# A change to a kernel

A Trainium2 kernel in raw Bass. Each change is traced through the code before it is run; then its result is given, and at the end why.

## The inputs

From the reference program:

~~~python
D_MODEL = 1024
BATCH = 1
SEQ = 256
DEPTH = 2
CHUNK = 64
Q_BLOCK = 128
N_A_LAYERS = DEPTH // 2
N_B_LAYERS = DEPTH - N_A_LAYERS
SSM_GROUP = 16
SSM_GROUPS = D_MODEL // SSM_GROUP
SSM_STATE = 64
DT_MIN = 0.001
DT_MAX = 0.1
N_HEADS = 16
QK_NOPE_DIM = 64
QK_ROPE_DIM = 32
V_HEAD_DIM = 64
Q_LORA_RANK = 256
KV_LORA_RANK = 256
ROPE_THETA = 10000.0
ATTN_SCALE = 1.0 / math.sqrt(QK_NOPE_DIM + QK_ROPE_DIM)
D_FF = ((8 * D_MODEL + 3 * 256 - 1) // (3 * 256)) * 256
EPS = 1e-6
HEAD_DIM = 64
MEM_LEN = 256
MEM_HEADS = 4
MEM_W = MEM_HEADS * HEAD_DIM
MIX_W = D_MODEL
BR_W = MIX_W - MEM_W
A_HEADS = BR_W // HEAD_DIM
B_HEADS = BR_W // (2 * HEAD_DIM)
LORA_W = 64
LORA_A = 64
N_A = DEPTH // 2
N_B = DEPTH - N_A
A_SHIFT = 3 * BR_W + LORA_W + LORA_A
A_IN = A_SHIFT + BR_W + 2 * MEM_W
B_IN = 2 * BR_W + 2 * MEM_W
NORM_EPS = 1e-6
LNX_EPS = 64e-5
_drawn_inputs = setup_inputs
def setup_inputs(seed=0):
    out = dict(first_inputs(seed))
    for name, value in second_inputs(seed + 1).items():
        if name != "x":
            out[name + "_2"] = value
    return out
def setup_inputs(seed=0):
    import zlib
    import numpy as np
    out = dict(_drawn_inputs(seed))
    spreads = {}
    factors = {'norm1_g': 7.839,
     'norm2_g': 2.709,
     's5_lam_re': 200.0,
     's5_b_glu': 8.0,
     'kv_ada_b': 3.423,
     'kv_norm_g': 8.0,
     'kv_a_norm_g': 8.0,
     'k_nope_norm_g': 8.0,
     'k_rope_norm_g': 8.0,
     'mla_q_norm_g': 8.0,
     'mla_q_nope_norm_g': 8.0,
     'mla_q_rope_norm_g': 8.0,
     'mem_norm_2': 8.0,
     'a_lnx_b_2': 22.008,
     'b_lam_k1_2': 25.53,
     'post_norm_2': 2.799,
     'a_w2_2': 8.0,
     'a_a0_2': 8.0,
     'a_a2_2': 3.308,
     'a_k_k_2': 8.0,
     'a_k_a_2': 8.0,
     'a_r_k_2': 2.908,
     'a_lnx_w_2': 8.0,
     'kv_norm_2': 8.0,
     'b_lam_q2_2': 2.921,
     'b_lam_k2_2': 32.109,
     'b_subln_2': 22.161}
    for name, (base, spread) in spreads.items():
        noise = np.random.default_rng([zlib.crc32(name.encode()), seed]).standard_normal(out[name].shape)
        drawn = base * np.exp(spread * noise) if base else spread * noise
        out[name] = __import__('jax').numpy.asarray(drawn.astype(out[name].dtype))
    for name, factor in factors.items():
        out[name] = (out[name] * factor).astype(out[name].dtype)
    return out
~~~

## The kernel

This version passes the check below. Parts that the changes do not touch are left out, as marked.

~~~python
from contextlib import ExitStack
import math
import numpy as np
import concourse.bass as bass
from concourse import mybir
F32 = mybir.dt.float32
I32 = mybir.dt.int32
ALU = mybir.AluOpType
ACT = mybir.ActivationFunctionType
AX_X = mybir.AxisListType.X
P = 128
T = 256
D = 1024
KC = D // P
# ... lines 15 to 30 left out
MW = 256
BR = 768
# ... lines 33 to 36 left out
HB = 6
# ... lines 38 to 41 left out
LAM_INIT = 0.8 - 0.6 * math.exp(-0.3)
SLOTS = 6
LAG = 3
RING = 4
# ... lines 46 to 102 left out
    bias = np.zeros((P, HB, 2, T), np.float32)
# ... lines 104 to 108 left out
    at, cols = {}, 0
# ... lines 110 to 136 left out
def blocks_kernel(nc, a, constants, out):
    ctx = ExitStack()
    with ctx:
# ... lines 140 to 144 left out
        ada = sb("ada", 7 * 16)
        c_act = sb("c_act", KC)
        gains = sb("gains", 8 * KC)
# ... lines 148 to 150 left out
        stat = sb("stat", 4 * T)
# ... lines 152 to 155 left out
        eps_column = sb("eps_column", 1)[:, :]
        psum = ctx.enter_context(nc.psum_tensor("psum", [P, 8, 512], F32))
        sems = {}
        def done(name):
            if name not in sems:
                sems[name] = ctx.enter_context(nc.semaphore(name))
            return sems[name]
# ... lines 163 to 170 left out
        use = {}
# ... lines 172 to 175 left out
            def step(self):
                self.n += 1
                self.last = (done(self.name), self.n)
                return done(self.name), 1
            def signals(self, name):
                made[name] = made.get(name, 0) + 1
                self.last = (done(name), made[name])
                return done(name), 1
            def empties(self, key):
                b, n = use[key]
                self.last = (emptied[b], n)
                return emptied[b], 1
        def next_bank(key, pool="a"):
            b = POOLS[pool][turns[pool] % len(POOLS[pool])]
            turns[pool] += 1
            n = bank_uses[b]
            bank_uses[b] += 1
            use[key] = (b, n + 1)
            return emptied[b], n
        def fills(key):
            return filled[use[key][0]], 1
        def filled_at(key):
            b, n = use[key]
            return filled[b], n
        def emptied_at(key):
            b, n = use[key]
            return emptied[b], n
        def bank_of(key):
            return psum[:, use[key][0], :]
# ... lines 205 to 209 left out
        ident, ones, half = con("ident"), con("ones"), con("half")
        VEC_AT, VEC_N = vector_rows()
        VEC_LOADS = [sum(x[0] == i for x in VEC_AT.values()) for i in range(3)]
        def col(name, j):
            i, r, _ = VEC_AT[name]
            return vec[:, i * P + r + j:i * P + r + j + 1]
        def cols(name, j, k):
            i, r, _ = VEC_AT[name]
            return vec[:, i * P + r + j:i * P + r + j + k]
# ... lines 219 to 223 left out
        rstd = stat[:, 2 * T:3 * T]
        xT3 = xT[:, :].rearrange("p (k t) -> p k t", t=T)
        hT3 = hT[:, :].rearrange("p (k t) -> p k t", t=T)
        sq3 = sq[:, :].rearrange("p (k t) -> p k t", t=T)
# ... lines 228 to 273 left out
        row_late = rows[:, :]
# ... lines 275 to 313 left out
        m1 = Carver(2 * (2 * T + 2 * MW))
# ... lines 315 to 321 stand in the diff
        krope_tok = m1(2 * DR).rearrange("p (b n) -> p b n", n=DR)
        k_tok1, q_tok1 = [m1(2 * H1 * DQK).rearrange("p (b h n) -> p b h n", b=2, n=DQK) for _ in range(2)]
        v1 = m1(2 * D).rearrange("p (b n) -> p b n", n=D)
# ... lines 325 to 332 left out
        pos_i = m1(2)
        pos_f = m1(2)
# ... lines 335 to 342 left out
        memT = aring[:, 2 * D:4 * D].rearrange("p (k t) -> p k t", t=T)
        mem_sq = acc[:, :].rearrange("p (k t) -> p k t", t=T)
        memn = [mem_sq, aring[:, 0:2 * D].rearrange("p (k t) -> p k t", t=T)]
        k_mem = [e2(2 * T).rearrange("p (m t) -> p m t", t=T) for _ in range(2)]
        v_mem = [e2(2 * MW).rearrange("p (b n) -> p b n", n=MW) for _ in range(2)]
# ... lines 348 to 386 left out
        yP = sq3
        out_sq = [ar7.rearrange("p x i t -> p (x i t)")[:, 0:KC * T].rearrange("p (k t) -> p k t", t=T)]
# ... lines 389 to 399 left out
        both = f2(SLOTS * 2 * T).rearrange("p (s c t) -> p s c t", c=2, t=T)
# ... lines 401 to 437 left out
        HEAD_LAG = 2
# ... lines 439 to 442 left out
        def in_columns(name, w, n_cols, order=None):
# ... lines 444 to 483 left out
        order = list(range(2 * RING))
        uses = [[] for _ in places]
        place, turn, before = [], [], []
        for i, (_, _, key) in enumerate(weights):
# ... lines 488 to 504 left out
        def _(eng):
            pe = Program("tensor")
            def mm(dst, w, x, first=True, last=True):
                return eng.matmul(dst, w, x, start=first, stop=last)
            def panel():
                i = taken[0]
                taken[0] += 1
                return slot(i), (panel_landed[place[i]], 16 * turn[i])
# ... lines 513 to 542 left out
            def keep_warm(n, pool="a"):
                b = POOLS[pool][turns[pool] % len(POOLS[pool])]
                eng.wait_ge(emptied[b], bank_uses[b])
                for _ in range(n):
                    mm(psum[:, b, 0:T], ones, const_sb[:, 0:T])
# ... lines 548 to 565 left out
            def row_columns(blk, row, pool):
                eng.wait_ge(*emptied_at(("row", blk)))
                eng.wait_ge(*next_bank(("ada", blk), pool))
                ps = bank_of(("ada", blk)).rearrange("p (x n) -> p x n", n=P)
                for x in range(4):
                    last = eng.transpose(ps[:, x, :], row[:, x * P:(x + 1) * P], ident)
                last.then_inc(*fills(("ada", blk)))
            def ada_rows(blk, pool="a"):
                eng.wait_ge(done("ada_used"), KC * (blk - EARLY // KC + 1))
                eng.wait_ge(*next_bank(("row", blk), pool))
                ps = bank_of(("row", blk))
                for x in range(4):
                    last = mm(ps[32 * x:32 * x + 32, :], ones[:, 0:32], acc[:, x * 512:(x + 1) * 512])
                last.then_inc(*fills(("row", blk)))
# ... lines 580 to 696 left out
            def own_inputs(kh, r):
                eng.wait_ge(*next_bank(("y5", kh, r), "b"))
                for x in range(4):
                    for k4 in range(4):
                        g = 32 * kh + 8 * k4 + 2 * x + r
                        eng.matmul(y5_at(kh, r, k4, x), U[:, g, :], toep4[:, :, g, :], start=x == 0, stop=False,
                                   skip_group_check=True)
# ... lines 704 to 764 left out
            def mean_square(key, chunks, src, sig, count, pool="a"):
                eng.wait_ge(*next_bank(key, pool))
                ps = bank_of(key)
                for k in range(chunks):
# ... lines 769 to 781 stand in the diff
                    m = min(256, n_cols - 256 * i)
                    w, landed = panel()
                    eng.wait_ge(*landed)
                    key = (*name, i) if isinstance(name, tuple) else (name, i)
                    eng.wait_ge(*next_bank(key, pool))
                    ps = bank_of(key).rearrange("p (m t) -> p m t", t=T)
                    for j in range(m // P):
                        for k in range(chunks):
                            if ready and i == order[0] and j == 0:
                                eng.wait_ge(done(ready[0]), ready[1] + k + 1)
# ... lines 792 to 804 stand in the diff
                                              hid[:, 2 * j + kk, :], start=(j == 0 and kk == 0 and c % 2 == 0),
                                              stop=(j == NDN - 1 and kk == 1), skip_group_check=True)
                            if j == NDN - 1 and kk == 1 and c % 2:
                                last.then_inc(*fills(("dn", l, c // 2)))
                    if j < NDN - 1:
                        last.then_inc(*pe.signals("down_used"))
                for j in range(NDN):
                    g, landed = panel()
                    eng.wait_ge(*landed)
                    u, landed = panel()
                    eng.wait_ge(*landed)
                    if j == 0:
                        eng.wait_ge(done("raw_shift"), l + 1)
                        for key, w in ((("gate0", l), g), (("gu", l, 0), u)):
                            eng.wait_ge(*next_bank(key))
                            ps = bank_of(key)
                            for k in range(KC):
# ... lines 822 to 830 stand in the diff
                            continue
                        eng.wait_ge(*next_bank(("gu", l, c)))
                        ps = bank_of(("gu", l, c)).rearrange("p (m t) -> p m t", t=T)
                        for i, w in enumerate((g, u)):
# ... lines 835 to 875 left out
            def ada_beside(j):
                if j in (2, 4, 7):
                    ada_rows({2: 3, 4: 4, 7: 5}[j])
                if j in (3, 5, 8):
# ... lines 880 to 886 stand in the diff
                    for b in range(2):
# ... lines 888 to 907 stand in the diff
            eng.wait_ge(*landed)
            for b in range(2):
                ps = bank_of(("kva", b))
                for k in range(KC):
                    if b == 0:
                        eng.wait_ge(done("h_ready"), KC + k + 1)
                    mm(ps[:, 0:RKV], hT3[:, k, b * P:(b + 1) * P], w[:, k, :], k == 0, k == KC - 1)
            w, landed = panel()
            eng.wait_ge(*landed)
            for b in range(2):
                ps = bank_of(("kva", b))
# ... lines 919 to 924 stand in the diff
                eng.wait_ge(*next_bank(("cqt", b)))
                ps = bank_of(("cqt", b))
                for k in range(KC):
                    if b == 0:
# ... lines 929 to 936 stand in the diff
                eng.wait_ge(*next_bank(name, "b"))
                ps = bank_of(name).rearrange("p (k b t) -> p k b t", k=2, b=2)
                for b in range(2):
                    eng.wait_ge(*emptied_at((src, b)))
                    for k in range(2):
                        last = eng.transpose(ps[:, k, b, :], latent_tok[i][:, b, k * P:(k + 1) * P], ident)
                last.then_inc(*fills(name))
            eng.wait_ge(*emptied_at("ckvT"))
            for name, x, width, pool in (("kv", latent[0], 4 * P, "a"), ("q1", latent[1], 4 * DQK, "b")):
                if name == "q1":
                    eng.wait_ge(*emptied_at("cqT"))
                for hh in range(2):
                    w, landed = panel()
# ... lines 950 to 960 left out
            vw, landed = panel()
# ... lines 962 to 1017 left out
            w, landed = panel()
            eng.wait_ge(*landed)
            eng.wait_ge(*next_bank(("a_in", A_ORDER[0])))
            ps = bank_of(("a_in", A_ORDER[0])).rearrange("p (m t) -> p m t", t=T)
            for j in range(2):
                for k in range(KC):
# ... lines 1024 to 1031 stand in the diff
            eng.wait_ge(done("tanh_ready"), 1)
            for i in range(NBR // 2):
                if i == NBR // 2 - 1:
                    project("a_in", hT3, A_IN, order=A_ORDER[4:5])
# ... lines 1036 to 1196 left out
            for i in range(4):
# ... lines 1198 to 1201 left out
                for j in range(2):
                    for k in range(KC) if i > 1 else range(NBR):
                        if i == 0 and j == 0:
                            eng.wait_ge(done("mixed"), KC - NBR + k + 1)
                        last = eng.matmul(ps[:, j, :], out0[i][0][:, k, j * P:(j + 1) * P], mixT[0][:, k, :],
# ... lines 1207 to 1217 stand in the diff
                eng.wait_ge(*landed)
                eng.wait_ge(*next_bank(("v_sh", i)))
# ... lines 1220 to 1373 left out
        def _(eng):
            v = Program("vector")
            V = nc.vector
            def tt(dst, x, y, op):
                return V.tensor_tensor(dst, x, y, op)
            def ts(dst, x, s1, s2, op0, op1=ALU.bypass):
                return V.tensor_scalar(dst, x, s1, s2, op0, op1)
            def stt(dst, x, s, y, op0, op1):
                return V.scalar_tensor_tensor(dst, x, s, y, op0, op1)
# ... lines 1383 to 1397 left out
            def ada_bias(blk):
                to = ADA_ORDER[blk]
                name, at = ("ada_b", 16 * to) if to < 6 else ("kv_ada_b", 0)
                dst, bias = ada[:, to * 16:to * 16 + 16], cols(name, at, 16)
                if blk < EARLY // KC:
                    eng.wait_ge(*emptied_at(("ada", blk)))
                    tt(dst, dst, bias, ALU.add).then_inc(*v.step())
                else:
                    eng.wait_ge(*filled_at(("ada", blk)))
                    tt(dst.rearrange("p (y x) -> p y x", x=4), ada_picked(blk), bias.rearrange("p (y x) -> p y x", x=4),
                       ALU.add).then_inc(*v.empties(("ada", blk)))
            def modulation(slot, layer, which, gain):
                g = gains[:, slot * KC:(slot + 1) * KC]
# ... lines 1411 to 1420 stand in the diff
                V.memset(toep[0:P - P5 * (t + 1), t, :], 0.0).then_inc(*v.signals("toeplitz_clear"))
# ... lines 1422 to 1615 left out
            for i in range(4):
                eng.wait_ge(*emptied_at(("glu", i)))
                for m in range(2):
                    k = 2 * i + m
                    tt(sq3[:, k, :], sq3[:, k, :], hT3[:, k, :], ALU.mult).then_inc(*v.step())
# ... lines 1621 to 1638 stand in the diff
                tt(stat[:, 0:T], bank_of(("gu", l, 0))[:, 0:T], rstd, ALU.mult).then_inc(*v.step())
                eng.wait_ge(*v.last)
                eng.wait_ge(done("silu_ready"), l * NGU + 1)
                stt(hid[:, 0, :], stat[:, 0:T], columns[:, 1:2], hid[:, 0, :], ALU.add, ALU.mult)\
# ... lines 1643 to 1659 left out
            def attend(at, steps=None):
                for u in steps or range(at.n + LAG + 1):
# ... lines 1662 to 1666 left out
                    if 1 <= u <= at.n:
                        w = u - 1
                        eng.wait_ge(*emptied_at(("s", at.name, w)))
                        V.reciprocal(at.soft[:, 2, w:w + 1], at.soft[:, 1, w:w + 1]).then_inc(*v.step())
                        eng.wait_ge(*v.last)
                        x = at.pslots[:, w % SLOTS, 0:at.keys(w)]
                        ts(x, x, at.soft[:, 2, w:w + 1], None, ALU.mult).then_inc(*v.signals("prob_" + at.name))
                    if u > LAG:
                        w = u - LAG - 1
                        eng.wait_ge(*filled_at(("o", at.name, w)))
# ... lines 1677 to 1701 stand in the diff
            ang = [angle[:, i, :, :] for i in range(3)]
            eng.wait_ge(*v.last)
            ts(ang[1], ang[0], 1.0 / TWO_PI, ROUND, ALU.mult, ALU.add).then_inc(*v.step())
            eng.wait_ge(*v.last)
            ts(ang[1], ang[1], -ROUND, None, ALU.add).then_inc(*v.step())
            for part in (PI2_A, PI2_B, PI2_C):
                eng.wait_ge(*v.last)
                stt(ang[0], ang[1], -part, ang[0], ALU.mult, ALU.add).then_inc(*v.step())
            eng.wait_ge(*v.last)
            ts(ang[0], ang[0], math.pi * (1 - 1e-7), -math.pi * (1 - 1e-7), ALU.min, ALU.max).then_inc(*v.step())
            eng.wait_ge(*v.last)
            ts(ang[1], ang[0], math.pi / 2, None, ALU.add).then_inc(*v.step())
            eng.wait_ge(*v.last)
            ts(ang[2], ang[1], math.pi, -TWO_PI, ALU.is_gt, ALU.mult).then_inc(*v.step())
            eng.wait_ge(*v.last)
            tt(ang[1], ang[1], ang[2], ALU.add).then_inc(*v.step())
# ... lines 1718 to 1723 stand in the diff
                ts(latent_ss[:, 1, x], latent_ss[:, 0, x], 1.0 / n, EPS, ALU.mult, ALU.add)\
# ... lines 1725 to 1733 stand in the diff
                for i in range(2):
                    f = angle[:, i, b, :].unsqueeze(1).unsqueeze(1).to_broadcast([P, n, 2, DR // 2])
# ... lines 1736 to 1798 left out
            for t in range(H1 + HEAD_LAG + 1):
# ... lines 1800 to 1813 left out
                if t > HEAD_LAG and (t - HEAD_LAG - 1) % 2:
                    pair = (t - HEAD_LAG - 1) // 2
                    eng.wait_ge(*filled_at(("o1", pair)))
                    V.tensor_copy(o1[:, pair, :], bank_of(("o1", pair))[:, 0:T]).then_inc(*v.empties(("o1", pair)))
            g = modulation(0, 1, 4, cols("norm2_g", KC, KC))
            V.tensor_copy(raw_h[:, :, T], ada_cols(1, 3)).then_inc(*v.signals("raw_shift"))
            for c in range(KC):
                eng.wait_ge(*filled_at(("wo1", c // 2)))
                ps = bank_of(("wo1", c // 2)).rearrange("p (m t) -> p m t", t=T)
                stt(xT3[:, c, :], ps[:, c % 2, :], ada_cols(1, 2)[:, c:c + 1], xT3[:, c, :], ALU.mult, ALU.add)\
                    .then_inc(*(v.empties(("wo1", c // 2)) if c % 2 else v.step()))
# ... lines 1825 to 1842 stand in the diff
            eng.wait_ge(*filled_at(("a_in", A_ORDER[0])))
            tt(a9, bank_of(("a_in", A_ORDER[0])).rearrange("p (m t) -> p m t", t=T),
               rstd.unsqueeze(1).to_broadcast([P, 2, T]), ALU.mult).then_inc(*v.empties(("a_in", A_ORDER[0])))
            shifts = [0]
            def add_shifted(panels):
                for i in panels:
                    key, pos = ("a_in", i), A_ORDER.index(i)
# ... lines 1850 to 1924 left out
            for l in range(1, 6):
                for g in range(NU // 8):
                    us = slice(8 * g, 8 * g + 8)
                    pair = [(key, x) for key, x in (("lx", x7), ("ly", y7)) if not (key == "lx" and l == 5)]
# ... lines 1929 to 1979 left out
            ts(stat[h12, 0:T], bank_of("var7")[h12, 0:T], 1.0 / HD, LNX_EPS, ALU.mult, ALU.add).then_inc(*v.empties("var7"))
            eng.wait_ge(done("y7_root"), 1)
            V.reciprocal(rstd[h12], stat[h12, T:2 * T]).then_inc(*v.signals("y7_rstd"))
            for i in range(3):
# ... lines 1984 to 1987 left out
                tt(yc7[:, two, :], yc7[:, two, :], kk_gain[:, two, :], ALU.mult).then_inc(*v.step())
# ... lines 1989 to 2009 stand in the diff
                eng.wait_ge(*filled_at(("k_sh", i)))
                ps = bank_of(("k_sh", i)).rearrange("p (m t) -> p m t", t=T)
                tt(kT[:, 2 * i:2 * i + 2, :], ps, rstd.unsqueeze(1).to_broadcast([P, 2, T]), ALU.mult)\
                    .then_inc(*v.empties(("k_sh", i)))
            scale_chunks(hT3, cols("pre_norm_2", KC, KC), "h_scaled")
            minus_lam = columns2[:, 36:37]
            eng.wait_ge(*emptied_at("lam2"))
            stt(minus_lam, columns2[:, 34:35], -1.0, columns2[:, 35:36], ALU.mult, ALU.add).then_inc(*v.step())
            eng.wait_ge(*v.last)
            ts(minus_lam, minus_lam, -LAM_INIT, None, ALU.add).then_inc(*v.step())
# ... lines 2020 to 2085 left out
        def _(eng):
            s = Program("scalar")
            def act(dst, x, f, **k):
                return eng.activation(dst, x, f, **k)
# ... lines 2090 to 2228 left out
            def squares(r):
                for pair in range(4):
                    if r >= len(UPDATES):
                        eng.wait_ge(done("post_added"), KC * (r - len(UPDATES)) + 2 * (pair + 1))
                    else:
                        key = UPDATES[r]
                        eng.wait_ge(*emptied_at((*key, pair)))
                    if r == 2:
                        act(raw_h[:, 2 * pair, 0:T], xT3[:, 2 * pair, :], ACT.Identity,
                            scale=gains[:, 2 * pair:2 * pair + 1]).then_inc(*s.signals("raw_ready0"))
                    if r == 3:
                        act(raw_a[:, 2 * pair, :], xT3[:, 2 * pair, :], ACT.Identity,
                            scale=cols("pre_norm_2", 0, KC)[:, 2 * pair:2 * pair + 1]).then_inc(*s.signals("raw_ready0"))
                    act(sq[:, pair * 2 * T:(pair + 1) * 2 * T], xT[:, pair * 2 * T:(pair + 1) * 2 * T], ACT.Square)\
                        .then_inc(*s.signals("squares"))
            def root(key):
# ... lines 2245 to 2250 stand in the diff
                    act(dst[:, k, :], dst[:, k, :], ACT.Identity, bias=ada_cols(layer, which)[:, k:k + 1])\
                        .then_inc(*s.signals("h_ready"))
            def swiglu(l, extra=lambda c: None):
                eng.wait_ge(*emptied_at(("gate0", l)))
                act(hid[:, 0, :], hid[:, 0, :], ACT.Silu, bias=gains[:, 7 * KC:7 * KC + 1])\
# ... lines 2256 to 2262 left out
            def attend(at, steps=None):
                for u in steps or range(at.n + LAG):
                    if u < at.n:
# ... lines 2266 to 2269 left out
                        act(at.pslots[:, u % SLOTS, 0:at.keys(u)], bank_of(key)[:, 0:at.keys(u)], ACT.Exp,
                            bias=at.soft[:, 0, u:u + 1], accum_out=at.soft[:, 1, u:u + 1]).then_inc(*s.empties(key))
                    if LAG <= u < at.n + LAG:
                        w = u - LAG
                        eng.wait_ge(*filled_at(("pt", at.name, w)))
                        ps = bank_of(("pt", at.name, w))
                        if w >= 4:
# ... lines 2277 to 2290 stand in the diff
            for m, names in enumerate((("k_nope_norm_g", "k_rope_norm_g"), ("mla_q_nope_norm_g", "mla_q_rope_norm_g"))):
# ... lines 2292 to 2307 stand in the diff
            eng.wait_ge(done("latent_mean"), 3)
            act(latent_ss[:, 2, :], latent_ss[:, 1, :], ACT.Sqrt).then_inc(*s.signals("latent_root"))
            eng.wait_ge(done("latent_rstd"), 1)
            for b in range(2):
                ps = bank_of(("kva", b))
                act(latent_tok[0][:, b, :], ps[:, 0:RKV], ACT.Identity, scale=latent_ss[:, 0, b:b + 1])\
                    .then_inc(*s.step())
                act(krope_tok[:, b, :], ps[:, RKV:RKV + DR], ACT.Identity, scale=latent_ss[:, 0, 2 + b:3 + b])\
                    .then_inc(*s.empties(("kva", b)))
# ... lines 2317 to 2323 stand in the diff
                for dst, key, scale in ((k_mem[l], ("k_mem", l, 0), HD ** -0.5), (v_mem[l], ("v_mem", l, 0), 1.0)):
                    eng.wait_ge(*filled_at(key))
                    act(flat(dst), bank_of(key), ACT.Copy, scale=scale).then_inc(*s.empties(key))
            memory_kv(0)
            for i, (key, gain) in enumerate((("ckvT", "kv_a_norm_g"), ("cqT", "mla_q_norm_g"))):
# ... lines 2329 to 2474 left out
            act(stat[0:2 * NBR, T:2 * T], stat[0:2 * NBR, 0:T], ACT.Sqrt).then_inc(*s.signals("y7_root"))
            def output(l):
                for i in range(4):
                    key = ("out", l, i)
                    eng.wait_ge(*filled_at(key))
# ... lines 2480 to 2490 stand in the diff
                act(sq[:, two], xT[:, two], ACT.Square).then_inc(*s.signals("squares"))
            eng.dma_start(alibi, constants[:, CONST_ALIBI:].rearrange("p (h b t) -> p h b t", b=2, t=T))\
               .then_inc(done("alibi_landed"), 16)
            eng.dma_start(post_gain, a["post_norm_2"][1].partition_broadcast(P)).then_inc(done("post_gain_landed"), 16)
            root(("ms", 5))
            eng.wait_ge(*filled_at(("k_sh", 2)))
            act(flat(kT[:, 4:6, :]), bank_of(("k_sh", 2)), ACT.Copy).then_inc(*s.empties(("k_sh", 2)))
# ... lines 2498 to 2609 left out
~~~

## The check

Each version is built for the chip and then run in the instruction-level simulator with its race detector on. The run must end, and the outputs must be finite and agree with the reference within bounds. A version can fail by a data race, a semaphore race, a deadlock, NaN or inf, wrong values, a read of memory that it has not written, or a refusal by the build. The simulator fills memory that was never written with NaN and refuses most reads of bytes that still belong to an earlier tile.

## Change 1, to the kernel above

~~~diff
--- before.py
+++ after.py
@@ -315,7 +315,11 @@
         h2 = m1(KC * T).rearrange("p (k t) -> p k t", t=T)
         raw_h = carve(m1.o - KC * T, KC * (T + 1)).rearrange("p (k t) -> p k t", t=T + 1)
         raw_a = aring[:, 0:KC * T].rearrange("p (k t) -> p k t", t=T)
-        sq_half = [stat[:, 0:T], stat[:, 3 * T:4 * T]]
+        pair_sum = stat[:, :].rearrange("p (m t) -> p m t", t=T)[:, 0:4:3, :]
+        square_sum = stat[:, 0:T]
+        root_cols, rstd_cols = stat[:, T:T + 2], stat[:, T + 4:T + 6]
+        SUMS = [("ms", 1), ("ms", 2), ("ms", 3), ("ms", 4), ("ms_out", 0), ("ms", 5)]
+        COLUMN_NORMS = [("ms", 1), ("ms", 2), ("ms_out", 0)]
         a9 = stat[:, 0:2 * T].rearrange("p (m t) -> p m t", t=T)
         latent = [m1(2 * T).rearrange("p (k t) -> p k t", t=T) for _ in range(2)]
         latent_tok = [m1(2 * RKV).rearrange("p (b n) -> p b n", n=RKV) for _ in range(2)]
@@ -769,13 +773,25 @@
                     eng.wait_ge(done(sig), count(k))
                     last = mm(ps[:, 0:T], ones, src[:, k, :], k == 0, k == chunks - 1)
                 last.then_inc(*fills(key))
-            def mean_halves(key, n):
+            def mean_of_sum(key):
                 eng.wait_ge(*next_bank(key))
+                eng.wait_ge(done("square_sums"), SUMS.index(key) + 1)
+                mm(bank_of(key)[:, 0:T], ones, square_sum).then_inc(*fills(key))
+            def mean_columns(key, direct=(), pool="a"):
+                eng.wait_ge(*next_bank(key, pool))
                 ps = bank_of(key)
-                for h in range(2):
-                    eng.wait_ge(done("square_halves"), 2 * n + h + 1)
-                    last = mm(ps[:, 0:T], ones, sq_half[h], h == 0, h == 1)
+                for x, (sig, n, src) in enumerate((*direct, ("square_sums", SUMS.index(key) + 1, square_sum))):
+                    eng.wait_ge(done(sig), n)
+                    for b in range(2):
+                        last = eng.matmul(ps[:, b:b + 1], src[:, b * P:(b + 1) * P], ones[:, 0:1],
+                                          start=x == 0 and b == 0, stop=x == len(direct), skip_group_check=True)
                 last.then_inc(*fills(key))
+            def spread_rstd(key):
+                eng.wait_ge(done("rstd_columns"), COLUMN_NORMS.index(key) + 1)
+                ps = bank_of(key)
+                for b in range(2):
+                    last = mm(ps[:, T + b * P:T + (b + 1) * P], rstd_cols[:, b:b + 1].to_broadcast([P, P]), ident)
+                last.then_inc(*pe.signals("rstd_spread"))
             def project(name, x, n_cols, chunks=KC, ready=None, pool="a", order=None):
                 order = order or range((n_cols + 255) // 256)
                 for i in order:
@@ -792,13 +808,15 @@
                             last = mm(ps[:, j, :], w[:, k, j * P:(j + 1) * P], x[:, k, :], k == 0, k == chunks - 1)
                     last.then_inc(*fills(key))
             def swiglu(l, h_base, extra):
-                for i in range(4):
-                    eng.wait_ge(*next_bank(("dn", l, i), "b"))
+                dn_free = [next_bank(("dn", l, i), "b") for i in range(4)]
                 dn = [bank_of(("dn", l, i)).rearrange("p (m t) -> p m t", t=T) for i in range(4)]
                 def down(j):
                     w, landed = panel()
                     eng.wait_ge(*landed)
                     for kk in range(2):
+                        if j == 0 and kk == 0:
+                            for i in range(4):
+                                eng.wait_ge(*dn_free[i])
                         eng.wait_ge(*emptied_at(("gu", l, 2 * j + kk)))
                         for c in range(KC):
                             last = eng.matmul(dn[c // 2][:, c % 2, :], w[:, kk, c * P:(c + 1) * P],
@@ -822,9 +840,13 @@
                                 if w is g:
                                     eng.wait_ge(done(f"raw_ready{k % 2}"), KC // 2 * l + k // 2 + 1)
                                 last = mm(ps[:, 0:T + 1], w[:, k, 0:P], raw_h[:, k, :], k == 0, k == KC - 1)
+                                if w is u and l == 0 and k == 1:
+                                    mean_columns(("ms", 1))
+                                if w is u and l == 0 and k == 3:
+                                    spread_rstd(("ms", 1))
                             last.then_inc(*fills(key))
-                            if w is g:
-                                mean_halves(("ms", 1 + 2 * l), l)
+                            if w is g and l:
+                                mean_of_sum(("ms", 3))
                     for m in range(2):
                         c = 2 * j + m
                         if c == 0:
@@ -880,7 +902,7 @@
                     row_columns({3: 3, 5: 4, 8: 5}[j], row_late, "a")
             swiglu(0, 0, ada_beside)
             eng.wait_ge(done("mem_landed"), 16)
-            for i in range(4):
+            def memory_columns(i):
                 eng.wait_ge(*next_bank(("memT", i)))
                 ps = bank_of(("memT", i)).rearrange("p (k b t) -> p k b t", k=2, b=2)
                 for k in range(2):
@@ -888,20 +910,22 @@
                         last = eng.transpose(ps[:, k, b, :], mem_nat[:, b, (2 * i + k) * P:(2 * i + k + 1) * P], ident)
                 last.then_inc(*fills(("memT", i)))
             def memory_kv(l):
-                project(("k_mem", l), memn[l], MW, ready=("memn_ready", KC * l))
+                project(("k_mem", l), memn[l], MW, ready=("memn_ready", KC * l), pool="b")
                 w, landed = panel()
                 eng.wait_ge(*landed)
-                eng.wait_ge(*next_bank(("v_mem", l, 0)))
+                eng.wait_ge(*next_bank(("v_mem", l, 0), "b"))
                 ps = bank_of(("v_mem", l, 0)).rearrange("p (b n) -> p b n", n=MW)
                 for b in range(2):
                     for k in range(KC):
                         last = mm(ps[:, b, :], memn[l][:, k, b * P:(b + 1) * P], w[:, k, :], k == 0, k == KC - 1)
                 last.then_inc(*fills(("v_mem", l, 0)))
-            keep_warm(2)
-            mean_square(("ms", 2), KC, sq3, "squares", lambda k: 4 * 1 + k // 2 + 1)
-            ada_rows(6)
-            row_columns(6, row_late, "a")
-            keep_warm(2)
+            memory_columns(0)
+            memory_columns(1)
+            mean_columns(("ms", 2), [("squares", 4 + k // 2 + 1, sq3[:, k, :]) for k in range(4, KC)], "b")
+            memory_columns(2)
+            spread_rstd(("ms", 2))
+            memory_columns(3)
+            ada_rows(6, "b")
             for b in range(2):
                 eng.wait_ge(*next_bank(("kva", b)))
             w, landed = panel()
@@ -919,6 +943,8 @@
                 for k in range(KC):
                     last = mm(ps[:, RKV:RKV + DR], hT3[:, k, b * P:(b + 1) * P], w[:, k, :], k == 0, k == KC - 1)
                 last.then_inc(*fills(("kva", b)))
+            row_columns(6, row_late, "b")
+            mean_square("ms_mem", KC, mem_sq, "mem_squares", lambda k: 1, "b")
             w, landed = panel()
             eng.wait_ge(*landed)
             for b in range(2):
@@ -929,8 +955,6 @@
                         eng.wait_ge(done("h_ready"), 2 * KC + k + 1)
                     last = mm(ps[:, 0:RQ], h2[:, k, b * P:(b + 1) * P], w[:, k, :], k == 0, k == KC - 1)
                 last.then_inc(*fills(("cqt", b)))
-            mean_square("ms_mem", KC, mem_sq, "mem_squares", lambda k: 1, "b")
-            keep_warm(6)
             for i, (name, src) in enumerate((("ckvT", "kva"), ("cqT", "cqt"))):
                 if i == 0:
                     memory_kv(0)
@@ -1024,8 +1048,8 @@
                     if j == 0:
                         eng.wait_ge(done(f"raw_ready{k % 2}"), KC + k // 2 + 1)
                     last = mm(ps[:, j, :], w[:, k, j * P:(j + 1) * P], raw_a[:, k, :], k == 0, k == KC - 1)
-                if j == 0:
-                    mean_halves(("ms", 4), 2)
+                    if j == 1 and k == 2:
+                        mean_of_sum(("ms", 4))
             last.then_inc(*fills(("a_in", A_ORDER[0])))
             project("a_in", hT3, A_IN, ready=("h_scaled", 4 * KC), order=A_ORDER[1:4])
             eng.wait_ge(done("w2_landed"), 32)
@@ -1207,11 +1231,24 @@
                                           start=(i > 1 and j == 0 and k == 0), stop=(k == (KC if i > 1 else NBR) - 1),
                                           skip_group_check=True)
                 last.then_inc(*fills(("out", 0, i)))
-            mean_square(("ms_out", 0), KC, out_sq[0], "out_squares", lambda k: k // 2 + 1)
-            keep_warm(8)
-            project("k_sh", hT3, BR, ready=("raw_kv", 0), order=[0])
-            mean_halves(("ms", 5), 3)
-            project("k_sh", hT3, BR, order=[1])
+            mean_columns(("ms_out", 0), [("out_squares", 4, out_sq[0][:, k, :]) for k in (6, 7)])
+            keep_warm(1)
+            spread_rstd(("ms_out", 0))
+            keep_warm(2)
+            for i in range(2):
+                w, landed = panel()
+                eng.wait_ge(*landed)
+                key = ("k_sh", i)
+                eng.wait_ge(*next_bank(key))
+                ps = bank_of(key).rearrange("p (m t) -> p m t", t=T)
+                for k in range(KC):
+                    eng.wait_ge(done("raw_kv"), k + 1)
+                    for j in range(2):
+                        last = eng.matmul(ps[:, j, :], w[:, k, j * P:(j + 1) * P], hT3[:, k, :], start=k == 0 and j == 0,
+                                          stop=k == KC - 1, skip_group_check=True)
+                    if i == 1 and k == 3:
+                        mean_of_sum(("ms", 5))
+                last.then_inc(*fills(key))
             project("k_sh", h_kv, BR, ready=("h_scaled", 5 * KC), order=[2])
             for i in range(3):
                 w, landed = panel()
@@ -1411,10 +1448,17 @@
                 stt(g, ada_cols(layer, which), 1.0, gain, ALU.add, ALU.mult).then_inc(*v.step())
                 eng.wait_ge(*v.last)
                 return g
-            def square_half(n, h):
-                eng.wait_ge(done("squares"), [0, 8, 12, 16][n] + 2 * h + 2)
-                V.tensor_reduce(sq_half[h], sq3[:, 4 * h:4 * h + 4, :].rearrange("p k t -> p t k"), AX_X, ALU.add)\
-                    .then_inc(*v.signals("square_halves"))
+            def sum_squares(sig, base, pairs, src=sq3, last=3):
+                for pair in pairs:
+                    eng.wait_ge(done(sig), base + pair + 1)
+                    if pair == 1:
+                        tt(pair_sum, src[:, 0:2, :], src[:, 2:4, :], ALU.add).then_inc(*v.step())
+                    else:
+                        eng.wait_ge(*v.last)
+                        tt(pair_sum, pair_sum, src[:, 2 * pair:2 * pair + 2, :], ALU.add).then_inc(*v.step())
+                if pairs[-1] == last:
+                    eng.wait_ge(*v.last)
+                    tt(square_sum, pair_sum[:, 0, :], pair_sum[:, 1, :], ALU.add).then_inc(*v.signals("square_sums"))
             V.memset(eps_column, EPS).then_inc(*v.step())
             V.memset(rows[:, :], 0.0).then_inc(*v.signals("rows_clear"))
             for t in range(3):
@@ -1621,18 +1665,30 @@
                     eng.wait_ge(*v.last)
                     stt(xT3[:, k, :], sq3[:, k, :], ada_cols(0, 2)[:, k:k + 1], xT3[:, k, :], ALU.mult, ALU.add)\
                         .then_inc(*v.signals("x_ready"))
+                if i == 2:
+                    sum_squares("squares", 0, (1, 2))
+            sum_squares("squares", 0, (3,))
             def inverse_root(key):
                 eng.wait_ge(*emptied_at(key))
                 V.reciprocal(rstd, stat[:, T:2 * T]).then_inc(*v.step())
                 eng.wait_ge(*v.last)
-            def scale_chunks(dst, gain, sig, chunks=KC, src=xT3):
+            def inverse_columns(key):
+                n = COLUMN_NORMS.index(key) + 1
+                eng.wait_ge(done("root_columns"), n)
+                V.reciprocal(rstd_cols, root_cols).then_inc(*v.signals("rstd_columns"))
+                eng.wait_ge(done("rstd_spread"), n)
+                return bank_of(key)[:, T:2 * T]
+            def scale_chunks(dst, gain, sig, chunks=KC, src=xT3, by=rstd):
                 for k in range(chunks):
-                    stt(dst[:, k, :], src[:, k, :], gain[:, k:k + 1], rstd, ALU.mult, ALU.mult)\
+                    stt(dst[:, k, :], src[:, k, :], gain[:, k:k + 1], by, ALU.mult, ALU.mult)\
                         .then_inc(*v.signals(sig))
             def swiglu(l, extra):
                 columns = gains[:, 7 * KC:7 * KC + 2]
+                if l == 0:
+                    eng.wait_ge(done("rstd_kept"), 1)
                 eng.wait_ge(*filled_at(("gate0", l)))
-                V.tensor_copy(columns[:, 0:1], bank_of(("gate0", l))[:, T:T + 1]).then_inc(*v.step())
+                V.tensor_copy(columns[:, 0:1], bank_of(("gate0", l))[:, T:T + 1])\
+                    .then_inc(*(v.step() if l else v.empties(("ms", 1))))
                 tt(hid[:, 0, :], bank_of(("gate0", l))[:, 0:T], rstd, ALU.mult).then_inc(*v.empties(("gate0", l)))
                 eng.wait_ge(*filled_at(("gu", l, 0)))
                 V.tensor_copy(columns[:, 1:2], bank_of(("gu", l, 0))[:, T:T + 1]).then_inc(*v.step())
@@ -1677,25 +1733,22 @@
                         ps = bank_of(("o", at.name, w))
                         r, m = at.width(w)
                         V.tensor_copy(at.dst(w), ps[r:r + m, 0:P]).then_inc(*v.empties(("o", at.name, w)))
-            for h in range(2):
-                square_half(0, h)
-            inverse_root(("ms", 1))
-            scale_chunks(hT3, gains, "h_scaled")
+            scale_chunks(hT3, gains, "h_scaled", by=inverse_columns(("ms", 1)))
             def ada_beside(c):
                 for _ in range(2 if c < 10 else 1):
                     ada_panel()
                 if c in (7, 11, 17):
                     ada_bias({7: 3, 11: 4, 17: 5}[c])
             swiglu(0, ada_beside)
+            sum_squares("squares", 4, (1,), last=1)
             eng.wait_ge(*v.last)
             gk = modulation(1, "kv", 1, cols("kv_norm_g", 0, KC))
             gq = modulation(2, 1, 1, cols("norm1_g", KC, KC))
-            inverse_root(("ms", 2))
-            scale_chunks(hT3, gk, "h_scaled")
-            ada_bias(6)
-            scale_chunks(h2, gq, "h_scaled")
+            latent_gain = inverse_columns(("ms", 2))
+            scale_chunks(hT3, gk, "h_scaled", by=latent_gain)
+            scale_chunks(h2, gq, "h_scaled", by=latent_gain)
             eng.wait_ge(done("positions_landed"), 16)
-            V.tensor_copy(pos_f, pos_i.bitcast(I32)).then_inc(*v.step())
+            V.tensor_copy(pos_f, pos_i.bitcast(I32)).then_inc(*v.empties(("ms", 2)))
             eng.wait_ge(*v.last)
             for b in range(2):
                 ts(angle[:, 0, b, :], con("inv_freq"), pos_f[:, b:b + 1], None, ALU.mult).then_inc(*v.step())
@@ -1718,6 +1771,11 @@
             eng.wait_ge(*v.last)
             ts(ang[1], ang[1], math.pi * (1 - 1e-7), -math.pi * (1 - 1e-7), ALU.min, ALU.max)\
                 .then_inc(*v.signals("rotary_angles"))
+            ada_bias(6)
+            inverse_root("ms_mem")
+            def memory_rows(l):
+                scale_chunks(memn[l], cols("mem_norm_2", l * KC, KC), "memn_ready", src=memT)
+            memory_rows(0)
             eng.wait_ge(done("latent_squares"), 6)
             for i, n in enumerate((RKV, DR, RQ)):
                 x = slice(2 * i, 2 * i + 2)
@@ -1725,9 +1783,7 @@
                     .then_inc(*v.signals("latent_mean"))
             eng.wait_ge(done("latent_root"), 1)
             V.reciprocal(latent_ss[:, 0, :], latent_ss[:, 2, :]).then_inc(*v.signals("latent_rstd"))
-            inverse_root("ms_mem")
-            for l in range(2):
-                scale_chunks(memn[l], cols("mem_norm_2", l * KC, KC), "memn_ready", src=memT)
+            memory_rows(1)
             def turn(x, n, b, tells=None):
                 x4 = x.rearrange("p h (s m) -> p h s m", s=2)
                 t = [turned[:, i, 0:n, :].rearrange("p h (s m) -> p h s m", s=2) for i in range(2)]
@@ -1825,18 +1881,17 @@
                 if c % 2:
                     eng.wait_ge(*v.last)
                     ts(raw_h[:, c, 0:T], xT3[:, c, :], g[:, c:c + 1], None, ALU.mult).then_inc(*v.signals("raw_ready1"))
-            for h in range(2):
-                square_half(1, h)
+                if c in (5, 7):
+                    sum_squares("squares", 8, (c // 2 - 1,))
+            sum_squares("squares", 8, (3,))
             inverse_root(("ms", 3))
             scale_chunks(hT3, g, "h_scaled")
             swiglu(1, lambda c: None)
-            eng.wait_ge(*v.last)
+            sum_squares("squares", 12, (1, 2, 3))
             keep = columns2[:, 0:19]
             ts(keep, cols("a_shift_mu_2", 0, 19), -1.0, 1.0, ALU.mult, ALU.add).then_inc(*v.step())
             keep_k = columns2[:, 19:25]
             ts(keep_k, cols("a_k_a_2", 0, 6), -1.0, 1.0, ALU.mult, ALU.add).then_inc(*v.step())
-            for h in range(2):
-                square_half(2, h)
             inverse_root(("ms", 4))
             V.memset(shifted[:, :, :, 0:1], 0.0).then_inc(*v.signals("shift_clear"))
             scale_chunks(hT3, cols("pre_norm_2", 0, KC), "h_scaled")
@@ -1989,21 +2044,19 @@
                 for c in (2 * i, 2 * i + 1):
                     eng.wait_ge(*v.last)
                     tt(hT3[:, c, :], yc7[:, c, :], v7[:, c, :], ALU.add).then_inc(*v.signals("mixed"))
-            inverse_root(("ms_out", 0))
-            for c in range(KC + 1):
-                if c < KC:
-                    stt(yP[:, c, :], yP[:, c, :], cols("post_norm_2", 0, KC)[:, c:c + 1], rstd, ALU.mult, ALU.mult)\
-                        .then_inc(*v.signals("post_scaled"))
-                if c:
-                    eng.wait_ge(done("post_scaled"), c)
-                    tt(xT3[:, c - 1, :], xT3[:, c - 1, :], yP[:, c - 1, :], ALU.add).then_inc(*v.signals("post_added"))
+            sum_squares("out_squares", 0, (1, 2), out_sq[0], last=2)
+            post_scale = inverse_columns(("ms_out", 0))
+            for c in range(KC):
+                stt(yP[:, c, :], yP[:, c, :], cols("post_norm_2", 0, KC)[:, c:c + 1], post_scale, ALU.mult, ALU.mult)\
+                    .then_inc(*v.signals("post_scaled"))
+                eng.wait_ge(done("post_scaled"), c + 1)
+                tt(xT3[:, c, :], xT3[:, c, :], yP[:, c, :], ALU.add).then_inc(*v.signals("post_added"))
+            sum_squares("squares", 16, (1, 2, 3))
             for i in range(2):
                 tt(columns2[:, 32 + i:33 + i], col(f"b_lam_q{i + 1}_2", 0), col(f"b_lam_k{i + 1}_2", 0), ALU.mult)\
                     .then_inc(*v.signals("lam_products"))
             subln = columns2[:, 37:38]
-            ts(subln, col("b_subln_2", 0), 1.0 - LAM_INIT, None, ALU.mult).then_inc(*v.step())
-            for h in range(2):
-                square_half(3, h)
+            ts(subln, col("b_subln_2", 0), 1.0 - LAM_INIT, None, ALU.mult).then_inc(*v.empties(("ms_out", 0)))
             inverse_root(("ms", 5))
             scale_chunks(h_kv, cols("kv_norm_2", 0, KC), "h_scaled")
             for i in range(2):
@@ -2245,6 +2298,10 @@
                 eng.wait_ge(*filled_at(key))
                 act(stat[:, T:2 * T], bank_of(key)[:, 0:T], ACT.Sqrt, bias=eps_column, scale=1.0 / D)\
                     .then_inc(*s.empties(key))
+            def root_columns(key):
+                eng.wait_ge(*filled_at(key))
+                act(root_cols, bank_of(key)[:, 0:2], ACT.Sqrt, bias=eps_column, scale=1.0 / D)\
+                    .then_inc(*s.signals("root_columns"))
             def shift(dst, layer, which, base):
                 for k in range(KC):
                     eng.wait_ge(done("h_scaled"), base + k + 1)
@@ -2277,14 +2334,19 @@
                             eng.wait_ge(*filled_at(("o", at.name, w - 4)))
                         act(at.tslots[:, w % 4, 0:at.keys(w)], ps[:, 0:at.keys(w)], ACT.Copy)\
                             .then_inc(*s.empties(("pt", at.name, w)))
-            root(("ms", 1))
+            root_columns(("ms", 1))
+            eng.wait_ge(done("rstd_spread"), 1)
+            act(rstd, bank_of(("ms", 1))[:, T:2 * T], ACT.Copy).then_inc(*s.signals("rstd_kept"))
             shift(hT3, 0, 3, 0)
             swiglu(0, lambda c: take_row({5: 3, 9: 4, 15: 5}[c], row_late) if c in (5, 9, 15) else None)
-            for i in range(4):
+            def take_memory(i):
                 eng.wait_ge(*filled_at(("memT", i)))
                 act(memT[:, 2 * i:2 * i + 2, :].rearrange("p k t -> p (k t)"), bank_of(("memT", i)), ACT.Copy)\
                     .then_inc(*s.empties(("memT", i)))
+            act(gains[:, 3 * KC:3 * KC + 1], eps_column, ACT.Sqrt).then_inc(*s.step())
             squares(1)
+            take_memory(0)
+            take_memory(1)
             eng.dma_start(pos_i.bitcast(I32), a["positions"][0].rearrange("(b p) -> p b", p=P),
                           allow_slow_non_contiguous=True)\
                .then_inc(done("positions_landed"), 16)
@@ -2292,16 +2354,19 @@
                 for name, lo, hi in zip(names, (0, DN), (DN, DQK)):
                     x = a[name] if m == 0 else a[name][0]
                     eng.dma_start(gain_rows[:, m, lo:hi], x.partition_broadcast(P)).then_inc(done("gain_rows_landed"), 16)
-            root(("ms", 2))
+            root_columns(("ms", 2))
+            take_memory(2)
+            take_memory(3)
+            shift(hT3, "kv", 0, KC)
             take_row(6, row_late)
-            shift(hT3, "kv", 0, KC)
             shift(h2, 1, 0, 2 * KC)
-            eng.wait_ge(*emptied_at(("ada", 6)))
             act(flat(mem_sq), flat(memT), ACT.Square).then_inc(*s.signals("mem_squares"))
             eng.wait_ge(*filled_at(("ms", 2)))
             parts = [(("kva", b), 0, RKV, b) for b in range(2)] + [(("kva", b), RKV, RKV + DR, 2 + b) for b in range(2)]
             parts += [(("cqt", b), 0, RQ, 4 + b) for b in range(2)]
             for key, lo, hi, i in parts:
+                if i == 4:
+                    root("ms_mem")
                 eng.wait_ge(*filled_at(key))
                 act(sq[:, i * 256:i * 256 + hi - lo], bank_of(key)[:, lo:hi], ACT.Square, accum_out=latent_ss[:, 0, i:i + 1])\
                     .then_inc(*s.signals("latent_squares"))
@@ -2317,7 +2382,6 @@
             for b in range(2):
                 act(latent_tok[1][:, b, :], bank_of(("cqt", b))[:, 0:RQ], ACT.Identity, scale=latent_ss[:, 0, 4 + b:5 + b])\
                     .then_inc(*s.empties(("cqt", b)))
-            root("ms_mem")
             eng.wait_ge(done("rotary_angles"), 1)
             act(angle[:, 0:2], angle[:, 0:2], ACT.Sin).then_inc(*s.signals("rotary_ready"))
             def memory_kv(l):
@@ -2480,11 +2544,11 @@
                     ps = bank_of(key)
                     act(flat(out_sq[l][:, 2 * i:2 * i + 2, :]), ps, ACT.Square).then_inc(*s.signals("out_squares"))
                     act(flat(yP[:, 2 * i:2 * i + 2, :]), ps, ACT.Copy).then_inc(*s.empties(key))
-                root(("ms_out", l))
+                root_columns(("ms_out", l))
             output(0)
             for pair in range(4):
-                eng.wait_ge(done("post_added"), 2 * (pair + 1))
                 for k in (2 * pair, 2 * pair + 1):
+                    eng.wait_ge(done("post_added"), k + 1)
                     act(hT3[:, k, :], xT3[:, k, :], ACT.Identity, scale=cols("kv_norm_2", 0, KC)[:, k:k + 1])\
                         .then_inc(*s.signals("raw_kv"))
                 two = slice(pair * 2 * T, (pair + 1) * 2 * T)
~~~

### Trace

1. Hunks in order.
- `pair_sum` is `stat` columns 0:T and 3T:4T. `square_sum` is 0:T, `root_cols` T:T+2, `rstd_cols` T+4:T+6. `SUMS` and `COLUMN_NORMS` are new.
- PE gains `mean_of_sum`, `mean_columns` and `spread_rstd`, with semaphores `square_sums`, `rstd_columns` and `rstd_spread`.
- `swiglu` delays its dn bank waits, and the ms 1 norm moves inside the `("gu",0,0)` group.
- Memory transposes are split around ms 2. ms 2, row 6, ada 6, k_mem and v_mem move to pool b, and `ms_mem` comes before cqt.
- `mean_of_sum(("ms",4))` moves, ms_out becomes columns, and two k_sh panels are unrolled.
- Vector: `sum_squares`, `inverse_columns`, `by=`, later `ada_bias(6)`, split `memory_rows`.
- Scalar: `root_columns`, the `rstd` copy, `take_memory`, a dummy Sqrt into `gains`, and the wait on emptied ada 6 removed.

2. Are the column matmuls sound? `src[:, b*P:(b+1)*P]` is K=128, M=128, and `ones[:,0:1]` gives [128,1] in column b. Only x=0, b=0 has start. Column 1 then finds its bit clear and overwrites, which matches the accumulate rule on the Trainium skill's PSUM page. For ms 2, x=0..3 are chunks 4..7 and x=4 is `square_sum`, the sum of chunks 0..3, so the total is right. The spread multiplies a broadcast [128,128] by `ident`, giving rstd of token m on every partition, in T:2T of the same bank. Its start flags clear bits only, after `root_columns` has read the sums.

3. Sums and counts. ms 1: pair 1 waits squares 2 and adds chunks 0:2 to 2:4; pair 2 waits 3, pair 3 waits 4; then the halves are joined. ms 2 waits 6, with `last=1`, so it joins at once. ms 3 runs pairs 1, 2, 3 on 10, 11, 12. ms_out runs pairs 1, 2 on `out_squares` 2, 3 with direct chunks 6, 7 on 4. The order of `square_sums` 1..6 matches `SUMS`; `rstd_columns` 1..3 matches `COLUMN_NORMS`.

4. Could the scratch be overwritten? The later `stat[:,0:T]` write in `swiglu` follows `rstd_spread`, so PE has read `square_sum`. `root("ms_mem")` rewrites T:2T, including `rstd_cols`, but waits for a PE fill later than the ms 2 spread; MATMULs complete in program order.

5. Deadlock around ms 1? The PE stops inside gu 0 after k=1 for `square_sums` 1. Vector needs squares 4, from scalar, which needs nothing from gu. At k=3 it waits `rstd_columns` 1, which follows scalar's root. Bank ms 1 is emptied by Vector after `rstd_kept` and gate0. `dn_free` keeps the reserved counts, and all four waits precede the first down matmul.

6. Deadlock around ms 2? Memory transposes 0 and 1 precede ms 2, and scalar takes them before `root_columns`. Transpose 2 precedes the spread on PE, as `take_memory(2)` precedes Scalar's next work. h_scaled 17..24 no longer waits for ada 6. `root("ms_mem")` stands before the cqt squares, and PE emits ms_mem before cqt. `memory_kv(0)` gets `memn_ready` from `memory_rows(0)`, which follows `ada_bias(6)`, filled earlier on PE. No cycle.

7. Does the later `ada_bias(6)` leave a reader early? gk and gq were formed before block 6 in the old order too, and the 16 columns of gq's block hold a shift and scale together, so `ada_cols(1,0)` is in the block that gq already read. Block 6 serves later users.

8. The removed `eng.wait_ge(*emptied_at(("ada", 6)))`: what did it guard? `mem_sq` is `acc`, which `ada_rows(6)` reads on PE. `take_row(6)` empties row 6, so Scalar evidently follows that fill; its body is left out. The other side of the Square is its input, `memT`. `take_memory(2)` and `(3)` write `memT` on Scalar, after `root_columns(("ms",2))`. Then come `shift(hT3,...)`, `take_row(6)`, `shift(h2,...)` and `act(flat(mem_sq), flat(memT), ACT.Square)`. Which wait proves those copies complete?

9. Follow the waits. h_scaled 9..24 come from Vector, whose last dependence on Scalar is `root_columns` 2, issued before the copies. Row 6's fill comes from PE after transpose 3, which needs no `take_memory(3)` completion in the printed lines; the row's bank is in pool b. So memT chunks 4..7 are written and read by ScalarE with issue order alone. Formerly all copies preceded `squares(1)`, and `filled_at(("ms",2))` came back through PE from those squares; the ada 6 wait came back through row 6 as well. Both chains are now gone for takes 2 and 3. The old `post_scaled` loop waited even with an instruction between writer and reader, so issue order alone was not relied on there.

10. PSUM reads of bank ms 1. After `rstd_spread` 1, Scalar runs `act(rstd, bank_of(("ms", 1))[:, T:2 * T], ACT.Copy)` while Vector runs `scale_chunks(..., by=inverse_columns(("ms", 1)))` on the same columns and all partitions. Both are released by the same increment and nothing orders them. The Trainium skill's PSUM page counts ScalarE-read against VectorE-read in one bank and quadrant as a collision. `rstd_kept` orders only Vector's later work, the bank release among it. Whether the simulator flags two reads is not shown.

11. Remaining places. ms_out: `post_added` k+1 is waited per chunk, and the squares over `sq` follow chunk 2·pair+1. k_sh start only at j=0, k=0 suits one bank. Each `by` operand is the only PSUM tensor input of its `stt`. The dummy Sqrt writes gains slot 3, with no printed user. `pos_f` copy empties ms 2 after the h2 scaling on the same queue.

12. Weighing: arithmetic, counts and queue order come out right. Two unordered pairs remain: the ms 1 bank read by two engines, met first, and the `memT` read after Scalar's own unawaited writes. Both are races; the doubt is whether the detector counts reads against reads, and same-queue order on ScalarE. The forecast is a data race.

Verdict before the run: it fails with a data race (chance of passing: 42 in 100).

### Result

The version failed with a data race.

~~~text
PsumBankConflict: PSUM bank conflict (core 0): Activation READ(psum) and the earlier DVE READ(psum) both use PSUM bank 2, partitions 0-31, and nothing orders them: the earlier instruction is DVE instruction #235 and engine Activation is only synchronized with DVE instructions through #227.
Prior Instruction I-6277 : DVE TensorScalarPtr out=[dt.float32@hT_set+1792:[[2048, 128], [1, 256]]] in=[dt.float32@xT_set+1792:[[2048, 128], [1, 256]], dt.float32@gains_set+7:[[64, 128], [1, 1]], dt.float32@psum_set+1280:[[4096, 128], [1, 256]]] op0=AluOpType.mult reverse0=False op1=AluOpType.mult reverse1=False apply_transpose=False is_tensor_scalar_addr=False is_scalar_tensor_tensor=True is_tensor_tensor_scan=False negate_second_output=False  update:S[h_scaled]++1
Current Instruction I-7820 : ACT Activation wait:S[rstd_spread]>=1 out=[dt.float32@stat_set+512:[[1024, 128], [1, 256]]] in=[dt.float32@psum_set+1280:[[4096, 128], [1, 256]], 0, 1, 0] func=ActivationFunctionType.Copy  update:S[rstd_kept]++1
~~~

## Trying a fix

Step 10 found it: ACT I-7820 and DVE I-6277 (#235, eighth `scale_chunks` read) share bank 2, ordered only through #227. The copy must follow `h_scaled` 8, which `shift` awaits next anyway. Step 9's unawaited `memT` copies need `emptied_at(("memT", 3))` before the Square.

~~~diff
--- before.py
+++ after.py
@@ -2337,4 +2337,5 @@
             root_columns(("ms", 1))
             eng.wait_ge(done("rstd_spread"), 1)
+            eng.wait_ge(done("h_scaled"), KC)
             act(rstd, bank_of(("ms", 1))[:, T:2 * T], ACT.Copy).then_inc(*s.signals("rstd_kept"))
             shift(hT3, 0, 3, 0)
@@ -2361,4 +2362,5 @@
             take_row(6, row_late)
             shift(h2, 1, 0, 2 * KC)
+            eng.wait_ge(*emptied_at(("memT", 3)))
             act(flat(mem_sq), flat(memT), ACT.Square).then_inc(*s.signals("mem_squares"))
             eng.wait_ge(*filled_at(("ms", 2)))
~~~

The eight Vector reads raise `h_scaled` to 8 without needing `rstd_kept`, so the Scalar copy follows them all and no cycle forms. Vector then waits for `rstd_kept` before it releases the bank. The `memT` wait counts an increment that Scalar has already issued. The main risk is a later race that the first one hid: reused `stat`, `acc` or `gains` columns, whose other users stand partly in left-out lines. Chance of passing: 77 in 100.

The patched version passed the check.

The run confirms that the patched order passes the check; it was not run on a chip. The first wait cures the bank fault: all eight Vector reads end before the Scalar copy. It gives up the overlap of those reads with the copy and with the first shifts: "awaits next anyway" is loose, since `shift` waits for `base + k + 1`, chunk by chunk. The `memT` wait was not run alone, so its need is not proven. No further place shows in the printed lines.

## Why change 1 failed

The rule is in the message, and the Trainium skill's PSUM page states it too: two different engines on one bank and quadrant collide, reads against reads included. Before the change Scalar alone read the ms 1 bank, in `root`, and Vector scaled from `rstd` in SBUF.

A chip would be harmed if the reads overlap: that page reports error status 1004 and wrong data for ScalarE reads against VectorE reads. This kernel was not run there.

The trace in hindsight. The forecast was right. Step 10 decided it and named both instructions, the shared increment and the page's rule. The result settles its doubt: the checker does count two reads. The second suspected fault, in steps 8 and 9, is not in the message and was not run alone. Step 12 counts it as a race, but no run shows that, and the search for a wait in step 9 rests partly on left-out lines, such as the banks in each pool. The patched version adds a wait on `emptied_at(("memT", 3))`, which covers all four copies, since Scalar issues them in order and finishes them in order; whether the checker would have stopped there is not shown. Step 8's reading of `take_row(6)` and step 7's view of block 6 rested on left-out lines.

To carry over. When a broadcast operand moves from SBUF into a PSUM bank, list every access to that bank after the shared signal. Any two from different engines that touch the same 32-partition quadrant need an order between them, by one wait or a chain of waits, and this holds for two reads too.
